# A change to a kernel

A Trainium2 kernel in raw Bass. Each change is traced through the code before it is run; then its result is given, and at the end why.

## The inputs

From the reference program:

~~~python
D_MODEL = 2048
BATCH = 1
SEQ = 256
DEPTH = 1
DEC_BATCH = 8
DEC_SEQ = 4
PAST_LEN = 2048
PAGE_SIZE = 128
N_MIXERS = 4
D_MIX = D_MODEL
D_GROUP = D_MIX // N_MIXERS
N_SUB = 4
D_SUB = D_GROUP // N_SUB
N_PROJ = 8
CONV_A_W = 31
POOL_WINDOWS = (2, 4, 8, 16)
POOL_BUF = max(POOL_WINDOWS) - 1
SCONV_W = 3
CHUNK = 128
D_FF = int(math.ceil(D_MODEL * 8 / 3 / 256) * 256)
EPS = 1e-6
kernel_name = "hybrid_conv_pool_sconv_sgu_decoder_step"
_drawn_inputs = setup_inputs
def setup_inputs(seed: int = 0) -> dict:
    key = jax.random.key(seed)
    ks = jax.random.split(key, 32)
    f32 = jnp.float32
    nrm = lambda k, shape, s: jax.random.normal(k, shape, f32) * s
    return {
        "x_prompt": nrm(ks[0], (BATCH, SEQ, D_MODEL), 1.0),
        "x_sample": nrm(ks[1], (DEC_BATCH, DEC_SEQ, D_MODEL), 1.0),
        "state_conv_a": nrm(ks[2], (DEPTH, DEC_BATCH, CONV_A_W - 1, D_GROUP), 0.5),
        "state_pool": nrm(ks[3], (DEPTH, DEC_BATCH, POOL_BUF, D_GROUP), 1.0),
        "state_sconv": nrm(ks[4], (DEPTH, DEC_BATCH, SCONV_W - 1, D_GROUP), 0.5),
        "norm_mix_g": 1.0 + nrm(ks[5], (DEPTH, D_MODEL), 0.05),
        "w_in": nrm(ks[6], (DEPTH, D_MODEL, N_PROJ * D_GROUP), D_MODEL ** -0.5),
        "conv_a_w": nrm(ks[7], (DEPTH, CONV_A_W, D_GROUP), CONV_A_W ** -0.5),
        "conv_a_b": nrm(ks[8], (DEPTH, D_GROUP), 0.02),
        "ln_a_g": 1.0 + nrm(ks[9], (DEPTH, D_GROUP), 0.05),
        "ln_a_b": nrm(ks[10], (DEPTH, D_GROUP), 0.02),
        "pool_w": nrm(ks[11], (DEPTH, N_SUB, D_SUB, D_SUB), D_SUB ** -0.5),
        "pool_scale": 1.0 + nrm(ks[12], (DEPTH, D_GROUP), 0.1),
        "sconv_w": nrm(ks[13], (DEPTH, SCONV_W, D_GROUP), SCONV_W ** -0.5),
        "sgu_ln_g": 1.0 + nrm(ks[14], (DEPTH, D_GROUP), 0.05),
        "sgu_ln_b": nrm(ks[15], (DEPTH, D_GROUP), 0.02),
        "sgu_w": nrm(ks[16], (DEPTH, N_SUB, CHUNK, CHUNK), CHUNK ** -0.5),
        "sgu_b": 1.0 + nrm(ks[17], (DEPTH, N_SUB, CHUNK), 0.05),
        "out_norm_g": 1.0 + nrm(ks[18], (DEPTH, D_MIX), 0.05),
        "w_out": nrm(ks[19], (DEPTH, D_MIX, D_MODEL), D_MIX ** -0.5),
        "norm_ffn_g": 1.0 + nrm(ks[20], (DEPTH, D_MODEL), 0.05),
        "w_gate": nrm(ks[21], (DEPTH, D_MODEL, D_FF), D_MODEL ** -0.5),
        "w_up": nrm(ks[22], (DEPTH, D_MODEL, D_FF), D_MODEL ** -0.5),
        "w_down": nrm(ks[23], (DEPTH, D_FF, D_MODEL), D_FF ** -0.5),
        "final_norm_g": 1.0 + nrm(ks[24], (D_MODEL,), 0.05),
    }
def setup_inputs(seed=0):
    import zlib
    import numpy as np
    out = dict(_drawn_inputs(seed))
    spreads = {}
    factors = {'conv_a_b': 3.422, 'ln_a_b': 7.105, 'sgu_ln_b': 2.856, 'sgu_b': 4.098}
    for name, (base, spread) in spreads.items():
        noise = np.random.default_rng([zlib.crc32(name.encode()), seed]).standard_normal(out[name].shape)
        drawn = base * np.exp(spread * noise) if base else spread * noise
        out[name] = __import__('jax').numpy.asarray(drawn.astype(out[name].dtype))
    for name, factor in factors.items():
        out[name] = (out[name] * factor).astype(out[name].dtype)
    return out
~~~

## The kernel

This version passes the check below. Parts that the changes do not touch are left out, as marked.

~~~python
from contextlib import ExitStack
import concourse.bass as bass
from concourse import mybir
from concourse.alu_op_type import AluOpType as ALU
ACT = mybir.ActivationFunctionType
F32 = mybir.dt.float32
F32R = mybir.dt.float32r
P = 128
D = 2048
KD = D // P
SEQ = 256
NB, NS = 8, 4
T = SEQ + NB * NS
GRP = 512
NG = GRP // P
F = 5632
NF = F // GRP
CW = 31
PW = 15
SW = 3
EPS = 1e-6
TK = 2
TILE = TK * GRP
RING = 4
BANKS = 6
XQ = 8
AHEAD = RING - 1
GA, GS = CW - 1 + SEQ, CW - 1 + NS
PA, PS = PW + SEQ, PW + NS
CA, CS = SW - 1 + SEQ, SW - 1 + NS
GL, PL, CL = GA + NB * GS, PA + NB * PS, CA + NB * CS
A_VAL, A_GATE, POOL, C_H, C_B, C_C, D_U, D_V = range(8)
STRIPS = [A_GATE, A_VAL, POOL, D_V, D_U, C_H, C_C, C_B]
MIX_A, MIX_B, MIX_C, MIX_D = range(4)
OUT_ORDER = [MIX_B, MIX_D, MIX_A, MIX_C]
PER = D // (TK * P)
T_IN = 0
T_OUT = T_IN + len(STRIPS) * PER
T_G0 = T_OUT + (D // GRP) * PER
T_U0 = T_G0 + PER
T_LOOP = T_U0 + PER
PER_DN = GRP // (TK * P)
BODY = 2 * PER + (D // GRP) * PER_DN
T_END = T_LOOP + (NF - 1) * BODY
TILES = T_END + (D // GRP) * PER_DN
S_OUT = len(STRIPS)
S_G0 = S_OUT + D // GRP
S_U0 = S_G0 + 1
S_LOOP = S_U0 + 1
S_BODY = 2 + D // GRP
S_END = S_LOOP + (NF - 1) * S_BODY
S_ALL = S_END + D // GRP
assert XQ == PER
assert S_BODY * NG % BANKS == 0 and BODY % RING == 0
VECS = [("norm_mix_g", KD), ("conv_a_b", NG), ("ln_a_g", NG), ("ln_a_b", NG), ("pool_scale", NG),
        ("sgu_ln_g", NG), ("sgu_ln_b", NG), ("out_norm_g", KD), ("norm_ffn_g", KD), ("final_norm_g", KD),
        ("sconv_w", SW * NG), ("conv_a_w", CW * NG)]
VROW, NV = {}, 0
for _name, _rows in VECS:
    VROW[_name] = NV
    NV += _rows
NORM = {n: i for i, n in enumerate(["s1", "b_rms", "d_var", "d_rms", "a_var", "a_rms", "c_rms", "s2", "s3"])}
TAKEN = {n: ("var_ready", i + 1) for n, i in NORM.items()}
TAKEN.update({"d_mean": ("d_cent", NG), "a_mean": ("a_cent", NG)})
TAKEN.update({f"b{n}": ("b_out", n + 1) for n in range(NG)})
TAKEN.update({f"vt{n}": ("vt_ready", n + 1) for n in range(3)})
TAKEN.update({f"z{n}": ("d_out", n + 1) for n in range(NG)})
MISC = ["s1", "b0", "b1", "b2", "b3", "b_rms", "d_mean", "d_var", "vt0", "vt1", "vt2", "z0", "z1", "z2", "z3",
        "a_mean", "d_rms", "a_var", "a_rms", "c_rms", "s2", "s3"]
MISC_AT = {name: i for i, name in enumerate(MISC)}
TAPS = {16: 2, 17: 2, 18: 2, 19: 2, 20: 2, 21: 2, 22: 2, 28: 2, 29: 2, 30: 1, 37: 1, 40: 2,
        42: 1, 43: 2, 44: 2, 45: 1, 46: 1, 48: 2}
YP = (2 * NG, NG)
WARM = 10
FOLDED = (1, 2)
PARTS = (slice(0, 160), slice(160, T))
CG = 2
VG = NG - 2
assert sum(TAPS.values()) == CW
DR, AM = 50, 49
VAR_AT = {6: "s1", 35: "b_rms", 38: "d_var", DR + 1: "d_rms", AM + 4: "a_var", AM + 11: "a_rms", 66: "c_rms",
          T_G0 + 4: "s2"}
IN_PAIR = ("b_rms", "a_var", "a_rms")
def full_at(strip, n):
    return (NG - 1) * strip + n + 1
def use_of(strip, n):
    return NG * strip + n
def hybrid_step(nc, a, o):
    ctx = ExitStack()
    with ctx:
        def sb(name, cols, dt=F32):
            return ctx.enter_context(nc.sbuf_tensor(name, [P, cols], dt))
        def sem(name):
            return ctx.enter_context(nc.semaphore(name))
        def blocks(t, n=NG):
            return t.rearrange("p (n t) -> p n t", n=n)
# ... lines 97 to 100 left out
        wh, wl = sb("wh", RING * TILE, F32R), sb("wl", RING * TILE, F32R)
        X = blocks(x_sb[:, :], KD)
        XH, XL = blocks(xh_sb[:, :], KD), blocks(xl_sb[:, :], KD)
        MH, ML = blocks(mh_sb[:, :], KD), blocks(ml_sb[:, :], KD)
        NT = NG * T
        T0, T1, T2, T4 = (blocks(sb(f"work{i}", NT)[:, :]) for i in range(4))
        vt = sb("vt", 3 * GRP)[:, :].rearrange("p (c d) -> p c d", c=3)
        g_sb, p_sb, c_sb = sb("g_sb", NG * GL), sb("p_sb", NG * PL), sb("c_sb", NG * CL)
        G, PP, C = blocks(g_sb[:, :]), blocks(p_sb[:, :]), blocks(c_sb[:, :])
        SG = blocks(g_sb[:, 0:NT])
        HU = blocks(p_sb[:, 0:NT])
        sq_sb = sb("sq_sb", NT)
        SQ = blocks(sq_sb[:, :])
        pair = sb("pair", 3 * T)
        V_SUM = blocks(pair[:, 0:2 * T], 2)
        S_A, S_B = pair[:, 0:PL], pair[:, PL:2 * PL]
        norm0 = sb("norm0", 3 * T)
        SETS = [[t[:, i * T:(i + 1) * T] for i in range(3)] for t in (norm0, pair)]
        s_bc = sb("s_bc", T)
        s2_bc = sb("s2_bc", T)
        sum_sq, one_sq = sb("sum_sq", T), sb("one_sq", T)
        prod, prod_s = one_sq[:, 0:SEQ], sum_sq[:, 0:NG * NB * NS]
        ident, ones, ones_d, ones_g = (sb(n, P) for n in ("ident", "ones", "ones_d", "ones_g"))
# ... lines 124 to 130 left out
        WT, BD = blocks(wt[:, :]), blocks(bd[0:NB * NS, :])
        PWV, BROW = blocks(pw[:, :]), blocks(brow[0:1, :])
        def v(name, b):
            return vec[:, VROW[name] + b:VROW[name] + b + 1]
        def tap(k, b):
            return v("conv_a_w", k * NG + b)
        def halves(buf, b, width, first, at, n):
            prompt = buf[:, b, at:at + first]
            sample = buf[:, b, width:].rearrange("p (s r) -> p s r", s=NB)[:, :, at:at + n]
            return prompt, sample
        def g_at(b, k):
            return halves(G, b, GA, SEQ, k, NS)
        def p_at(b, k):
            return halves(PP, b, PA, SEQ, k, NS)
        def c_at(b, k):
            return halves(C, b, CA, SEQ, k, NS)
        def two(t):
            return t[:, 0:SEQ], t[:, SEQ:T].rearrange("p (s r) -> p s r", s=NB)
        def square_of(b):
            return (T1, T2, T4, SQ)[b // NG][:, b % NG, :]
        def last_square(b):
            return (T0, HU, SG, SQ)[b // NG][:, b % NG, :]
        def gained(b):
            return (T1, T2, T4, T0)[b // NG][:, b % NG, :]
        bank = [ctx.enter_context(nc.psum_tensor(f"bank{i}", [P, 512], F32)) for i in range(BANKS + 2)]
# ... lines 156 to 160 left out
        hi_ready, lo_ready, tile_used = sem("hi_ready"), sem("lo_ready"), sem("tile_used")
        banks_full, banks_free = sem("banks_full"), sem("banks_free")
        misc_full, b_out, vt_ready = sem("misc_full"), sem("b_out"), sem("vt_ready")
        x_hi, x_lo, y_hi, y_lo = sem("x_hi"), sem("x_lo"), sem("y_hi"), sem("y_lo")
        const_ready, pads_ready, bd_zero, masked = (sem(n) for n in ("const_ready", "pads_ready", "bd_zero", "masked"))
        sums, pool_chain, dve_chain, act_chain = (sem(n) for n in ("sums", "pool_chain", "dve_chain", "act_chain"))
        var_ready, sd_ready, r_ready = sem("var_ready"), sem("sd_ready"), sem("r_ready")
        gate_sig, glu_ready, conv_done = sem("gate_sig"), sem("glu_ready"), sem("conv_done")
        pin_ready, cin_ready, pooled = sem("pin_ready"), sem("cin_ready"), sem("pooled")
        d_cent, d_unit, vn_ready, d_out = sem("d_cent"), sem("d_unit"), sem("vn_ready"), sem("d_out")
        a_cent, a_unit, a_act, a_out = sem("a_cent"), sem("a_unit"), sem("a_act"), sem("a_out")
        squares, x_squares = sem("squares"), sem("x_squares")
        d_rms_ready, a_rms_ready, sums_dve, x_folded = (sem(n) for n in (
            "d_rms_ready", "a_rms_ready", "sums_dve", "x_folded"))
        halved, quartered = sem("halved"), sem("quartered")
        block_sum, short_done = sem("block_sum"), sem("short_done")
        scaled = [sem(f"scaled{m}") for m in range(4)]
        mix_hi, mix_lo = [sem(f"mix_hi{m}") for m in range(4)], [sem(f"mix_lo{m}") for m in range(4)]
        conv_s_prod, conv_s_done, conv_p_prod, conv_p_done = (sem(n) for n in (
            "conv_s_prod", "conv_s_done", "conv_p_prod", "conv_p_done"))
        ffn_silu, ffn_scaled = sem("ffn_silu"), sem("ffn_scaled")
        ffn_sig, h_hi, h_lo = sem("ffn_sig"), sem("h_hi"), sem("h_lo")
        a_stored, b_stored, v_stored, c_stored = (sem(n) for n in ("a_stored", "b_stored", "v_stored", "c_stored"))
        last_sq, y_ready, y_stored = sem("last_sq"), sem("y_ready"), sem("y_stored")
        y_gained, s_final, y_pool = sem("y_gained"), sem("s_final"), sem("y_pool")
        SEMS = {"b_out": b_out, "vt_ready": vt_ready, "var_ready": var_ready, "d_cent": d_cent, "a_cent": a_cent, "d_out": d_out}
        def w_rows(w, row, col):
            return w[row:row + TK * P, col:col + GRP].rearrange("(k p) n -> p k n", k=TK)
# ... lines 189 to 202 left out
        def loop_source(g, j):
            if j < PER or j >= BODY - PER:
                w, kt = (a["w_gate"], j) if j < PER else (a["w_up"], j - (BODY - PER))
                return w[kt * TK * P:(kt + 1) * TK * P, bass.ds(g * GRP + GRP, GRP)].rearrange("(k p) n -> p k n", k=TK)
            s, kt = divmod(j - PER, PER_DN)
            return w_down_rows(g, kt)[:, :, s * GRP:(s + 1) * GRP]
        def w_down_rows(g, kt):
            return a["w_down"][bass.ds(g * GRP + kt * TK * P, TK * P), :].rearrange("(k p) n -> p k n", k=TK)
        def slot(buf, t):
            return buf[:, (t % RING) * TILE:(t % RING + 1) * TILE]
        class Chain:
            def __init__(self, eng, s):
                self.eng, self.s, self.n = eng, s, 0
            def __call__(self, ins):
                self.n += 1
                ins.then_inc(self.s, 1)
                self.eng.wait_ge(self.s, self.n)
        def misc_bank(name):
            return bank[BANKS + MISC_AT[name] % 2]
        block = ctx.enter_context(nc.Block())
        @block.sync
        def _(sp):
            def load(t, src, lo_count, landed_in):
                if lo_count is not None:
                    sp.wait_ge(lo_ready, lo_count)
                sp.dma_start(slot(raw, t).rearrange("p (k n) -> p k n", k=TK), src).then_inc(raw_landed[landed_in], 16)
            for t in range(T_LOOP):
                if t < XQ:
                    bs = slice(t * TK, (t + 1) * TK)
                    sp.dma_start(X[:, bs, :], a["x"][:, bs, :]).then_inc(x_landed[t], 16)
                if t == 0:
                    for k, landed in ((0, first_landed), (1, raw_landed[0])):
                        sp.dma_start(raw[:, k * GRP:(k + 1) * GRP], tile_source(0)[:, k, :]).then_inc(landed, 16)
                else:
                    load(t, tile_source(t), t - RING + 1 if t >= RING else None, t % RING)
                if t == XQ:
                    sp.dma_start(WT, a["sgu_wt"]).then_inc(sgu_landed, 16)
                    for buf, width, name in ((G, GA, "hist_a"), (PP, PA, "hist_p"), (C, CA, "hist_c")):
                        sp.dma_start(buf[:, :, width:], a[name]).then_inc(hist_landed, 16)
                    sp.dma_start(PWV, a["pool_w"].rearrange("g c d -> c g d")).then_inc(mats_landed, 16)
                    sp.dma_start(brow[0:1, :], a["sgu_b"].rearrange("(u g) i -> u (g i)", u=1)).then_inc(mats_landed, 16)
            with sp.Fori(0, NF - 1) as g:
                for j in range(BODY):
                    t = T_LOOP + j
                    load(t, loop_source(g, j), g * BODY + (t - RING + 1), t % RING)
            for t in range(T_END, TILES):
                load(t, tile_source(t), t - RING + 1, t % RING)
            for i, h in enumerate(PARTS):
                for m in range(YP[i] // NG, KD // NG):
                    sp.wait_ge(y_ready, i * (KD - YP[0]) // NG + m - YP[i] // NG + 1)
                    bs = slice(m * NG, (m + 1) * NG)
                    sp.dma_start(o["y"][:, bs, h], X[:, bs, h]).then_inc(y_stored, 16)
                for m in range(YP[i] // NG):
                    sp.wait_ge(y_pool, i * YP[0] + m * NG + NG)
                    bs = slice(m * NG, (m + 1) * NG)
                    sp.dma_start(o["y"][:, bs, h], X[:, bs, h]).then_inc(y_stored, 16)
            sp.wait_ge(y_stored, 16 * len(PARTS) * (KD // NG))
            sp.wait_ge(a_stored, 16)
            sp.wait_ge(b_stored, 16)
            sp.wait_ge(v_stored, 16)
            sp.wait_ge(c_stored, 16)
        @block.gpsimd
        def _(pool):
# ... lines 266 to 269 left out
            pool.memset(ones[:, :], 1.0).then_inc(const_ready, 1)
            pool.memset(ones_d[:, :], 1.0 / D).then_inc(const_ready, 1)
            pool.memset(ones_g[:, :], 1.0 / GRP).then_inc(const_ready, 1)
            pool.memset(bd[0:NB * NS, :], 0.0).then_inc(bd_zero, 1)
            pool.memset(G[:, :, 0:CW - 1], 0.0).then_inc(pads_ready, 1)
            pool.memset(PP[:, :, 0:PW], 0.0).then_inc(pads_ready, 1)
            pool.memset(C[:, :, 0:SW - 1], 0.0).then_inc(pads_ready, 1)
            for t in range(PW):
                last = pool.memset(inv[:, t:t + 1], 1.0 / (t + 1))
            last.then_inc(pads_ready, 1)
            def sum_squares(b, last):
                if b == 0:
                    chain(pool.tensor_tensor(sum_sq[:, :], X[:, b, :], X[:, b, :], ALU.mult))
                    return
                chain(pool.tensor_tensor(one_sq[:, :], X[:, b, :], X[:, b, :], ALU.mult))
                ins = pool.tensor_tensor(sum_sq[:, :], sum_sq[:, :], one_sq[:, :], ALU.add)
                if b == last:
                    ins.then_inc(sums, 1)
                else:
                    chain(ins)
            for b in range(1, KD):
                if b == KD - 1 or b // NG in FOLDED and b % NG >= 2:
                    continue
                pool.wait_ge(*((x_folded, FOLDED.index(b // NG) + 1) if b // NG in FOLDED else (x_squares, b + 1)))
                ins = pool.tensor_tensor(sum_sq[:, :], square_of(0) if b == 1 else sum_sq[:, :], square_of(b), ALU.add)
                if b == KD - 2:
                    ins.then_inc(sums, 1)
                else:
                    chain(ins)
            pool.wait_ge(sgu_landed, 16)
            pool.affine_select(out=WT, in_=WT, compare_op=ALU.is_ge, fill=0.0, base=0,
                               pattern=[[0, NG], [1, P]], channel_multiplier=-1).then_inc(masked, 1)
            gs = G[:, :, GA:].rearrange("p b (s r) -> p b s r", s=NB)
            ys = T1[:, :, SEQ:].rearrange("p b (s r) -> p b s r", s=NB)
            ps = prod_s.rearrange("p (b s r) -> p b s r", b=NG, s=NB)
            pool.wait_ge(misc_full, MISC_AT["s1"] + 1)
            pool.wait_ge(vec_landed, 16)
            pool.wait_ge(banks_free, use_of(1, NG - 1) + 1)
            pool.wait_ge(hist_landed, 48)
            for b in range(NG):
                pool.tensor_scalar(ys[:, b], gs[:, b, :, 0:NS], tap(0, b), v("conv_a_b", b), ALU.mult,
                                   ALU.add).then_inc(conv_s_done, 1)
            for i, b in enumerate(range(NG - 1, VG - 1, -1)):
                acc = T1[:, b, 0:SEQ]
                for k in range(CW):
                    src, at = G[:, b, k:k + SEQ], i * CW + k
                    if k == 0:
                        pool.tensor_scalar(acc, src, tap(0, b), v("conv_a_b", b), ALU.mult, ALU.add).then_inc(conv_p_done, 1)
                        continue
                    with_samples = i == 0
                    pool.wait_ge(conv_p_done, at - 1 if k == 1 and i else at)
                    if with_samples:
                        w = vec[:, VROW["conv_a_w"] + k * NG:VROW["conv_a_w"] + (k + 1) * NG]
# ... lines 323 to 326 left out
                    if with_samples:
                        pool.wait_ge(conv_s_prod, k)
                        pool.tensor_tensor(ys, ys, ps, ALU.add).then_inc(conv_s_done, 1)
                    pool.wait_ge(conv_p_prod, at - i)
                    pool.wait_ge(conv_p_done, at)
                    pool.tensor_tensor(acc, acc, prod, ALU.add).then_inc(conv_p_done, 1)
            def block_sums(before, prior):
                pool.wait_ge(squares, before + 2)
                pool.wait_ge(misc_full, MISC_AT[prior] + 1)
                chain(pool.tensor_tensor(one_sq[:, :], SQ[:, 0, :], SQ[:, 1, :], ALU.add))
                for b in range(2, NG):
                    pool.wait_ge(squares, before + b + 1)
                    ins = pool.tensor_tensor(one_sq[:, :], one_sq[:, :], SQ[:, b, :], ALU.add)
                    if b == NG - 1:
                        ins.then_inc(block_sum, 1)
                    else:
                        chain(ins)
            def scale(m, y, r):
                for b in range(NG):
                    g = v("out_norm_g", m * NG + b).to_broadcast([P, T])
                    chain(pool.tensor_tensor(y[:, b, :], y[:, b, :], r, ALU.mult))
                    pool.tensor_tensor(y[:, b, :], y[:, b, :], g, ALU.mult).then_inc(scaled[m], 1)
# ... lines 349 to 353 left out
            for b in range(NG):
                pool.wait_ge(mix_hi[MIX_D], b + 1)
                pool.tensor_tensor(ML[:, MIX_D * NG + b, :], T4[:, b, :], MH[:, MIX_D * NG + b, :].bitcast(F32),
                                   ALU.subtract).then_inc(mix_lo[MIX_D], 1)
            pool.wait_ge(banks_free, use_of(6, NG - 1) + 1)
            for b in range(NG - CG, NG):
                for k in range(SW):
                    for h in range(2):
# ... lines 362 to 369 left out
                        if h == 1:
                            chain(ins)
                pool.tensor_tensor(T2[:, b, :], T2[:, b, :], s_bc[:, :], ALU.mult).then_inc(short_done, 1)
                if b == NG - CG:
                    block_sums(4 * NG, "a_var")
            pool.wait_ge(a_rms_ready, 1)
            scale(MIX_A, T1, SETS[1][1])
            block_sums(5 * NG, "a_rms")
            for b in range(KD):
                pool.wait_ge(banks_free, use_of(S_OUT + b // NG, b % NG) + 1)
                sum_squares(b, KD - 1)
            pool.wait_ge(misc_full, MISC_AT["s2"] + 1)
            for b in range(1, KD - NG):
                pool.wait_ge(last_sq, b + 1)
                ins = pool.tensor_tensor(sum_sq[:, :], last_square(0) if b == 1 else sum_sq[:, :], last_square(b), ALU.add)
                if b == KD - NG - 1:
                    ins.then_inc(sums, 1)
                else:
                    chain(ins)
            pool.wait_ge(y_gained, KD)
            for i, h in enumerate(PARTS):
                pool.wait_ge(s_final, i + 1)
                for b in range(YP[i]):
                    pool.tensor_tensor(X[:, b, h], gained(b)[:, h], s_bc[:, h], ALU.mult).then_inc(y_pool, 1)
        @block.scalar
        def _(act):
            chain = Chain(act, act_chain)
            act.dma_start(vec[:, :], a["vec"]).then_inc(vec_landed, 16)
            def hi(t, landed, used):
                act.wait_ge(raw_landed[t % RING], landed)
                if used is not None:
                    act.wait_ge(tile_used, used)
                act.activation(slot(wh, t), slot(raw, t), ACT.Copy).then_inc(hi_ready, 1)
            def hi_at(t):
                if t < TILES:
                    hi(t, 16 * (t // RING + 1), t - RING + 1 if t >= RING else None)
            def square(src, ready, count, prior=None):
                act.wait_ge(ready, count)
                if prior is not None:
                    act.wait_ge(misc_full, MISC_AT[prior] + 1)
                for b in range(NG):
                    act.activation(SQ[:, b, :], src[:, b, :], ACT.Square).then_inc(squares, 1)
            def root(k):
                act.wait_ge(var_ready, k + 1)
                s = SETS[k in [NORM[name] for name in IN_PAIR]]
                act.activation(s[1], s[0], ACT.Sqrt).then_inc(sd_ready, 1)
            def mixer_hi(m, src):
                for b in range(NG):
                    act.wait_ge(scaled[m], b + 1)
                    act.activation(MH[:, m * NG + b, :], src[:, b, :], ACT.Copy).then_inc(mix_hi[m], 1)
            def table(func):
                act.activation(scrap[:, :], ones[:, 0:1], func)
# ... lines 422 to 424 left out
            def x_part(q):
                act.wait_ge(x_landed[q], 16)
                for b in range(q * TK, (q + 1) * TK):
                    act.activation(XH[:, b, :], X[:, b, :], ACT.Copy, scale=v("norm_mix_g", b)).then_inc(x_hi, 1)
# ... lines 429 to 436 left out
            for t in range(T_LOOP):
# ... lines 438 to 517 left out
                if T_OUT < t <= T_G0 and t % PER == 0:
                    for b in range((t - T_OUT) // PER * NG - NG, (t - T_OUT) // PER * NG):
                        act.wait_ge(banks_free, use_of(S_OUT + b // NG, b % NG) + 1)
                        act.activation(XH[:, b, :], X[:, b, :], ACT.Copy, scale=v("norm_ffn_g", b)).then_inc(y_hi, 1)
                if t == T_U0:
                    for b in range(NG):
                        act.wait_ge(banks_free, use_of(S_G0, b) + 1)
                        act.activation(T0[:, b, :], SG[:, b, :], ACT.Sigmoid).then_inc(ffn_sig, 1)
            def hidden_hi(count):
                for b in range(NG):
                    act.wait_ge(banks_free, count + b + 1)
                    act.activation(MH[:, b, :], HU[:, b, :], ACT.Copy).then_inc(h_hi, 1)
            hidden_hi(use_of(S_U0, 0))
            with act.Fori(0, NF - 1) as g:
                for j in range(BODY):
                    t = T_LOOP + j + AHEAD
                    hi(t, g * (16 * BODY // RING) + 16 * (t // RING + 1), g * BODY + (t - RING + 1))
                    if j == PER:
                        for b in range(NG):
                            act.wait_ge(banks_free, g * (S_BODY * NG) + (use_of(S_LOOP, b) + 1))
                            act.activation(T0[:, b, :], SG[:, b, :], ACT.Sigmoid).then_inc(ffn_sig, 1)
                    if j == BODY - 1:
                        hidden_hi(g * (S_BODY * NG) + use_of(S_LOOP + S_BODY - 1, 0))
            def last_squares(m):
                for b in range(m * NG, m * NG + NG):
                    act.wait_ge(banks_free, use_of(S_END, b) + 1)
                    act.activation(last_square(b), X[:, b, :], ACT.Square).then_inc(last_sq, 1)
            def gain(m):
                for b in range(m * NG, m * NG + NG):
                    act.activation(gained(b), X[:, b, :], ACT.Copy, scale=v("final_norm_g", b)).then_inc(y_gained, 1)
            table(ACT.Sqrt)
            for t in range(T_END, TILES):
                hi_at(t + AHEAD)
                if t > T_END and (t - T_END) % PER_DN == 0:
                    last_squares((t - T_END) // PER_DN - 1)
                    gain((t - T_END) // PER_DN - 1)
            last_squares(KD // NG - 1)
            for i, h in enumerate(PARTS):
                act.wait_ge(var_ready, len(NORM) + i)
                act.activation(SETS[0][1][:, h], SETS[0][0][:, h], ACT.Sqrt).then_inc(sd_ready, 1)
            act.wait_ge(sums, 3)
            gain(KD // NG - 1)
        @block.vector
        def _(dve):
            chain = Chain(dve, dve_chain)
            taps_done = [0]
            def lo(t, count):
                dve.wait_ge(hi_ready, count)
                dve.tensor_tensor(slot(wl, t), slot(raw, t), slot(wh, t).bitcast(F32), ALU.subtract).then_inc(lo_ready, 1)
            def lo_at(t):
                if t < TILES:
                    lo(t, t + 1)
            def strip_block(strip, n, last_tile):
                if n < NG - 1:
                    dve.wait_ge(banks_full, full_at(strip, n))
                else:
                    dve.wait_ge(tile_used, last_tile + 1)
                return bank[use_of(strip, n) % BANKS]
            def in_block(strip, n):
                return strip_block(strip, n, (strip + 1) * PER - 1)
            def x_part(q):
                for b in range(q * TK, (q + 1) * TK):
                    dve.wait_ge(x_hi, b + 1)
                    dve.scalar_tensor_tensor(out=XL[:, b, :], in0=X[:, b, :], scalar=v("norm_mix_g", b),
                                             in1=XH[:, b, :].bitcast(F32), op0=ALU.mult, op1=ALU.subtract).then_inc(x_lo, 1)
            def var_out(name, k_set=0):
                dve.wait_ge(misc_full, MISC_AT[name] + 1)
                dve.tensor_scalar(SETS[k_set][0], misc_bank(name)[:, 0:T], EPS, None, ALU.add).then_inc(var_ready, 1)
            def inv_root(k, dst, k_set=0, cols=slice(0, T), final=None):
                var, r, t = (x[:, cols] for x in SETS[k_set])
                dst = dst[:, cols]
                dve.wait_ge(sd_ready, k + 1)
                chain(dve.reciprocal(r, r))
                chain(dve.tensor_tensor(t, r, r, ALU.mult))
                chain(dve.scalar_tensor_tensor(out=t, in0=t, scalar=-0.5, in1=var, op0=ALU.mult, op1=ALU.mult))
                ins = dve.scalar_tensor_tensor(out=dst, in0=t, scalar=1.5, in1=r, op0=ALU.add, op1=ALU.mult)
                if final is not None:
                    ins.then_inc(final, 1)
                    dve.wait_ge(final, 1 + max(k - NORM["s3"], 0))
                else:
                    chain(ins)
            def fold(dst, src, i):
                dve.tensor_tensor(dst[:, 0:2, :], src[:, 0:2, :], src[:, 2:4, :], ALU.add).then_inc(halved, 1)
                dve.wait_ge(halved, i)
                dve.tensor_tensor(dst[:, 0, :], dst[:, 0, :], dst[:, 1, :], ALU.add).then_inc(quartered, 1)
            def scale_mixer(m, y, k, k_set=0):
                r = SETS[k_set][1]
                inv_root(k, r, k_set)
                for b in range(NG):
                    dve.scalar_tensor_tensor(out=y[:, b, :], in0=y[:, b, :], scalar=v("out_norm_g", m * NG + b),
                                             in1=r, op0=ALU.mult, op1=ALU.mult).then_inc(scaled[m], 1)
            def mixer_lo(m, y):
                for b in range(NG):
                    dve.wait_ge(mix_hi[m], b + 1)
                    dve.tensor_tensor(ML[:, m * NG + b, :], y[:, b, :], MH[:, m * NG + b, :].bitcast(F32),
                                      ALU.subtract).then_inc(mix_lo[m], 1)
# ... lines 614 to 656 left out
            def residual(b, src):
                dve.tensor_tensor(X[:, b, :], src[:, 0:T], X[:, b, :], ALU.add).then_inc(banks_free, 1)
            def hidden(n, src):
                dve.tensor_tensor(HU[:, n, :], src[:, 0:T], SG[:, n, :], ALU.mult).then_inc(banks_free, 1)
            def hidden_lo(b, count):
                dve.wait_ge(h_hi, count)
                dve.tensor_tensor(ML[:, b, :], HU[:, b, :], MH[:, b, :].bitcast(F32), ALU.subtract).then_inc(h_lo, 1)
            def silu(count):
                for n in range(NG):
                    dve.wait_ge(ffn_sig, count + n + 1)
                    dve.tensor_tensor(SG[:, n, :], SG[:, n, :], T0[:, n, :], ALU.mult).then_inc(ffn_silu, 1)
                for n in range(NG):
                    dve.wait_ge(ffn_silu, count + n + 1)
                    dve.tensor_tensor(SG[:, n, :], SG[:, n, :], s_bc[:, :], ALU.mult).then_inc(ffn_scaled, 1)
# ... lines 671 to 680 left out
            for t in range(T_LOOP):
# ... lines 682 to 692 left out
                if t in FOLDED:
                    W = (T1, T2, T4)[t]
# ... lines 695 to 825 left out
            with dve.Fori(0, NF - 1) as g:
                def loop_block(i, n, j):
                    if n < NG - 1:
                        dve.wait_ge(banks_full, g * ((NG - 1) * S_BODY) + full_at(S_LOOP + i, n))
                    else:
                        dve.wait_ge(tile_used, g * BODY + (T_LOOP + j + 1))
                    return bank[use_of(S_LOOP + i, n) % BANKS]
                for j in range(BODY):
# ... lines 834 to 836 left out
                    if j == PER - 1:
                        for n in range(NG):
                            src = loop_block(0, n, j)
                            dve.tensor_tensor(SG[:, n, :], src[:, 0:T], s_bc[:, :], ALU.mult).then_inc(banks_free, 1)
                    if PER < j < BODY - PER and j % PER_DN == PER_DN - 1:
                        s = (j - PER) // PER_DN
# ... lines 843 to 847 left out
                        dve.wait_ge(ffn_scaled, g * NG + 2 * NG)
                        for n in range(NG):
                            hidden(n, loop_block(S_BODY - 1, n, j))
                            if n % TK == TK - 1:
                                for m in range(n - TK + 1, n + 1):
                                    hidden_lo(m, g * NG + (NG + m + 1))
                        lo(t, g * BODY + (t + 1))
            for t in range(T_END, TILES):
                lo_at(t + AHEAD)
                if (t - T_END) % PER_DN == PER_DN - 1:
                    s = (t - T_END) // PER_DN
                    for n in range(NG):
                        residual(s * NG + n, strip_block(S_END + s, n, t))
            dve.wait_ge(last_sq, KD - NG + 2)
            dve.tensor_tensor(one_sq[:, :], SQ[:, 0, :], SQ[:, 1, :], ALU.add).then_inc(sums_dve, 1)
            dve.wait_ge(misc_full, MISC_AT["s3"] + 1)
            for h in PARTS:
                dve.tensor_scalar(SETS[0][0][:, h], misc_bank("s3")[:, h], EPS, None, ALU.add).then_inc(var_ready, 1)
            for i, h in enumerate(PARTS):
                inv_root(NORM["s3"] + i, s_bc[:, :], cols=h, final=s_final)
                s_all = s_bc[:, h].unsqueeze(1).to_broadcast([P, NG, h.stop - h.start])
                for m in range(YP[i] // NG, KD // NG):
                    bs = slice(m * NG, (m + 1) * NG)
                    dve.wait_ge(y_gained, (m + 1) * NG)
                    dve.tensor_tensor(X[:, bs, h], (T1, T2, T4, T0)[m][:, :, h], s_all, ALU.mult).then_inc(y_ready, 1)
        @block.tensor
        def _(pe):
            def into(name):
                i = MISC_AT[name]
                if i >= 2:
                    s, count = TAKEN[MISC[i - 2]]
                    pe.wait_ge(SEMS[s], count)
                return misc_bank(name)
            def mean_of(name, ready, src):
                M = into(name)
                pe.wait_ge(*ready)
                pe.matmul(M[:, 0:T], ones_g[:, :], src, start=True, stop=True).then_inc(misc_full, 1)
            def turn(name, parts):
                for out, in_ in parts:
                    k = in_.shape[0]
                    last = pe.transpose(out, in_, ident[0:k, 0:k])
                last.then_inc(misc_full, 1)
            def products(t, banks, moving, first, last, free_count, moving_ready=None):
                W_H, W_L = (slot(x, t).rearrange("p (k n) -> p k n", k=TK) for x in (wh, wl))
                if moving_ready is not None:
                    pe.wait_ge(*moving_ready)
                for n in range(NG):
                    if first and not (isinstance(free_count, int) and free_count + n <= 0):
                        pe.wait_ge(banks_free, free_count + n)
                    for k in range(TK):
                        hi_, lo_ = moving(k)
                        cols = slice(n * P, (n + 1) * P)
                        pe.matmul(banks[n][:, 0:T], W_H[:, k, cols], hi_, start=(first and k == 0), stop=False)
                        pe.matmul(banks[n][:, 0:T], W_H[:, k, cols], lo_, start=False, stop=False)
                        mm = pe.matmul(banks[n][:, 0:T], W_L[:, k, cols], hi_, start=False, stop=(last and k == TK - 1))
                    if last and n < NG - 1:
                        mm.then_inc(banks_full, 1)
                mm.then_inc(tile_used, 1)
            def strip_banks(strip):
                return [bank[use_of(strip, n) % BANKS] for n in range(NG)]
            def tile(t, strip, kt, tiles, xh, xl, base, moving_ready=None):
                pe.wait_ge(lo_ready, t + 1)
                products(t, strip_banks(strip), lambda k: (xh[:, base + k, :], xl[:, base + k, :]), kt == 0,
                         kt == tiles - 1, use_of(strip, 0) - BANKS + 1, moving_ready)
# ... lines 912 to 914 left out
            for k in range(TK):
                pe.wait_ge(*((first_lo, 1) if k == 0 else (lo_ready, 1)))
                pe.wait_ge(x_lo, k + 1)
                for n in range(NG):
# ... lines 919 to 922 left out
                    mm = pe.matmul(out, w_l, XH[:, k, :], start=False, stop=False)
            mm.then_inc(tile_used, 1)
            for t in range(1, T_LOOP):
                if t < T_OUT:
# ... lines 927 to 930 left out
                    m, half = OUT_ORDER[kt // 2], kt % 2
                    tile(t, S_OUT + s, kt, PER, MH, ML, m * NG + half * TK,
                         (mix_lo[m], half * TK + TK) if s == 0 else None)
                else:
                    s, kt = divmod(t - T_G0, PER)
                    tile(t, S_G0 + s, kt, PER, XH, XL, kt * TK, (y_lo, kt * TK + TK) if s == 0 else None)
                if t == 5:
                    M = into("s1")
                    pe.wait_ge(const_ready, 4)
                    pe.wait_ge(sums, 1)
                    pe.matmul(M[:, 0:T], ones_d[:, :], sum_sq[:, :], start=True, stop=False)
                    pe.wait_ge(x_squares, KD)
                    pe.matmul(M[:, 0:T], ones_d[:, :], square_of(KD - 1), start=False, stop=True).then_inc(misc_full, 1)
                if 28 <= t <= 29:
                    for b in (0, 1) if t == 28 else (2, 3):
                        M = into(f"b{b}")
                        pe.wait_ge(pooled, b + 1)
                        if b == 0:
                            pe.wait_ge(mats_landed, 32)
                        pe.matmul(M[:, 0:T], PWV[:, b, :], T2[:, b, :], start=True, stop=True).then_inc(misc_full, 1)
                if t == 33:
                    mean_of("b_rms", (quartered, 1), SQ[:, 0, :])
                    mean_of("d_mean", (quartered, 2), V_SUM[:, 0, :])
                if t == 37:
                    mean_of("d_var", (quartered, 3), SQ[:, 0, :])
# ... lines 956 to 960 left out
                if t in (44, 46):
# ... lines 962 to 964 left out
                    for b in (0, 1) if t == 44 else (2, 3):
# ... lines 966 to 972 left out
                        bias = BROW[:, b, 0:NS].unsqueeze(1).to_broadcast([1, NB, NS])
                        pe.matmul(out, ones[0:1, :], bias, start=False, stop=True).then_inc(misc_full, 1)
                if t == AM:
                    M = into("a_mean")
# ... lines 977 to 979 left out
                    for b in range(NG):
                        last = pe.matmul(M[:, 0:T], ones_g[:, :], T1[:, b, :], start=(b == 0), stop=(b == NG - 1))
                    last.then_inc(misc_full, 1)
                if t == DR:
                    mean_of("d_rms", (block_sum, 1), one_sq[:, :])
# ... lines 985 to 990 left out
                if t == T_G0 + 3:
                    M = into("s2")
                    pe.wait_ge(sums, 2)
                    pe.matmul(M[:, 0:T], ones_d[:, :], sum_sq[:, :], start=True, stop=True).then_inc(misc_full, 1)
            with pe.Fori(0, NF - 1) as g:
                for j in range(BODY):
                    t = T_LOOP + j
                    down = PER <= j < BODY - PER
                    if down:
                        i, kt = (j - PER) // PER_DN + 1, (j - PER) % PER_DN
                        tiles, xh, xl, base = PER_DN, MH, ML, kt * TK
                    else:
                        i, kt = (0, j) if j < PER else (S_BODY - 1, j - (BODY - PER))
                        tiles, xh, xl, base = PER, XH, XL, kt * TK
                    pe.wait_ge(lo_ready, g * BODY + (t + 1))
                    products(t, strip_banks(S_LOOP + i), lambda k: (xh[:, base + k, :], xl[:, base + k, :]), kt == 0,
                             kt == tiles - 1, g * (NG * S_BODY) + (use_of(S_LOOP + i, 0) - BANKS + 1),
                             (h_lo, g * NG + NG) if j == PER else None)
            for t in range(T_END, TILES):
                s, kt = divmod(t - T_END, PER_DN)
                tile(t, S_END + s, kt, PER_DN, MH, ML, kt * TK, (h_lo, (NF - 1) * NG + kt * TK + TK) if s == 0 else None)
            M = into("s3")
            pe.wait_ge(sums, 3)
            pe.matmul(M[:, 0:T], ones_d[:, :], sum_sq[:, :], start=True, stop=False)
            pe.wait_ge(last_sq, KD - 1)
            pe.matmul(M[:, 0:T], ones_d[:, :], SQ[:, NG - 2, :], start=False, stop=False)
            pe.wait_ge(sums_dve, 1)
            pe.matmul(M[:, 0:T], ones_d[:, :], one_sq[:, :], start=False, stop=False)
            pe.wait_ge(last_sq, KD)
            pe.matmul(M[:, 0:T], ones_d[:, :], SQ[:, NG - 1, :], start=False, stop=True).then_inc(misc_full, 1)
def kernel(**inputs):
    import numpy as np
    import concourse.bacc as bacc
    from concourse.bass_utils import run_bass_kernel_spmd
    def rows(name):
        return np.asarray(inputs[name]).reshape(-1, P).T
    def history(name, width, new):
        h = np.asarray(inputs[name])[0].reshape(NB, width, NG, P).transpose(3, 2, 0, 1)
        return np.pad(h, ((0, 0), (0, 0), (0, 0), (0, new))).reshape(P, NG, NB * (width + new))
    tokens = np.concatenate([np.asarray(inputs["x_prompt"])[0], np.asarray(inputs["x_sample"]).reshape(NB * NS, D)])
    host = {
        "x": tokens.reshape(T, KD, P).transpose(2, 1, 0),
        "vec": np.concatenate([rows(name) for name, _ in VECS], axis=1),
        "hist_a": history("state_conv_a", CW - 1, NS),
        "hist_p": history("state_pool", PW, NS),
        "hist_c": history("state_sconv", SW - 1, NS),
        "sgu_wt": np.asarray(inputs["sgu_w"])[0].transpose(2, 0, 1),
    }
    for name in ("w_in", "w_out", "w_gate", "w_up", "w_down", "pool_w", "sgu_b"):
        host[name] = np.asarray(inputs[name])[0]
    shapes = {"y": (P, KD, T), "a": (P, NG, GL - SEQ), "p": (P, NG, PL - SEQ), "c": (P, NG, CL - SEQ),
              "v": (P, NG, NB * NS)}
    nc = bacc.Bacc("TRN2", target_bir_lowering=False, num_devices=1)
    arrays, ins = {}, {}
    for name, x in host.items():
        x = np.ascontiguousarray(x)
        arrays[f"in_{name}"] = x
        ins[name] = nc.dram_tensor(f"in_{name}", x.shape, mybir.dt.from_np(x.dtype), kind="ExternalInput").ap()
    outs = {n: nc.dram_tensor(f"out_{n}", s, F32, kind="ExternalOutput").ap() for n, s in shapes.items()}
    hybrid_step(nc, ins, outs)
    got = run_bass_kernel_spmd(nc, [arrays], core_ids=[0]).results[0]
    y = got["out_y"].transpose(2, 1, 0).reshape(T, D)
    def state(x, kept):
        def last(r):
            r = r[..., -kept:]
            return np.ascontiguousarray(r.transpose(2, 3, 1, 0).reshape(1, -1, kept, GRP))
        return last(x[:, :, None, :kept]), last(x[:, :, kept:].reshape(P, NG, NB, -1))
    new_a, new_p, new_c = (state(got[f"out_{n}"], k) for n, k in (("a", CW - 1), ("p", PW), ("c", SW - 1)))
    chunk_v = got["out_v"].transpose(2, 1, 0).reshape(1, NB, NS, GRP)
    return (np.ascontiguousarray(y[:SEQ]).reshape(1, SEQ, D), np.ascontiguousarray(y[SEQ:]).reshape(NB, NS, D),
            *new_a, *new_p, *new_c, np.ascontiguousarray(chunk_v))
~~~

## The check

Each version is built for the chip and then run in the instruction-level simulator with its race detector on. The run must end, and the outputs must be finite and agree with the reference within bounds. A version can fail by a data race, a semaphore race, a deadlock, NaN or inf, wrong values, a read of memory that it has not written, or a refusal by the build. The simulator fills memory that was never written with NaN and refuses most reads of bytes that still belong to an earlier tile.

## Change 1, to the kernel above

~~~diff
--- before.py
+++ after.py
@@ -68,10 +68,10 @@
 MISC = ["s1", "b0", "b1", "b2", "b3", "b_rms", "d_mean", "d_var", "vt0", "vt1", "vt2", "z0", "z1", "z2", "z3",
         "a_mean", "d_rms", "a_var", "a_rms", "c_rms", "s2", "s3"]
 MISC_AT = {name: i for i, name in enumerate(MISC)}
-TAPS = {16: 2, 17: 2, 18: 2, 19: 2, 20: 2, 21: 2, 22: 2, 28: 2, 29: 2, 30: 1, 37: 1, 40: 2,
-        42: 1, 43: 2, 44: 2, 45: 1, 46: 1, 48: 2}
+TAPS = {16: 2, 17: 2, 18: 2, 19: 2, 20: 2, 21: 2, 22: 2, 28: 2, 29: 2, 30: 2, 33: 1, 37: 1, 40: 2,
+        42: 1, 43: 2, 44: 2, 45: 1, 46: 1}
 YP = (2 * NG, NG)
-WARM = 10
+WARM = 9
 FOLDED = (1, 2)
 PARTS = (slice(0, 160), slice(160, T))
 CG = 2
@@ -173,6 +173,7 @@
         d_rms_ready, a_rms_ready, sums_dve, x_folded = (sem(n) for n in (
             "d_rms_ready", "a_rms_ready", "sums_dve", "x_folded"))
         halved, quartered = sem("halved"), sem("quartered")
+        last_full, last_free = sem("last_full"), sem("last_free")
         block_sum, short_done = sem("block_sum"), sem("short_done")
         scaled = [sem(f"scaled{m}") for m in range(4)]
         mix_hi, mix_lo = [sem(f"mix_hi{m}") for m in range(4)], [sem(f"mix_lo{m}") for m in range(4)]
@@ -219,6 +220,10 @@
                 self.eng.wait_ge(self.s, self.n)
         def misc_bank(name):
             return bank[BANKS + MISC_AT[name] % 2]
+        LAST = [[bank[use_of(S_ALL - 1, n) % BANKS] for n in range(NG)],
+                bank[BANKS:] + [bank[(use_of(S_ALL - 1, 0) - BANKS + NG + n) % BANKS] for n in range(2)]]
+        SUMS = LAST[0][0:2]
+        assert BANKS == NG + 2
         block = ctx.enter_context(nc.Block())
         @block.sync
         def _(sp):
@@ -288,11 +293,11 @@
                 else:
                     chain(ins)
             for b in range(1, KD):
-                if b == KD - 1 or b // NG in FOLDED and b % NG >= 2:
+                if b >= KD - 2 or b // NG in FOLDED and b % NG >= 2:
                     continue
                 pool.wait_ge(*((x_folded, FOLDED.index(b // NG) + 1) if b // NG in FOLDED else (x_squares, b + 1)))
                 ins = pool.tensor_tensor(sum_sq[:, :], square_of(0) if b == 1 else sum_sq[:, :], square_of(b), ALU.add)
-                if b == KD - 2:
+                if b == KD - 3:
                     ins.then_inc(sums, 1)
                 else:
                     chain(ins)
@@ -386,7 +391,7 @@
                     ins.then_inc(sums, 1)
                 else:
                     chain(ins)
-            pool.wait_ge(y_gained, KD)
+            pool.wait_ge(y_gained, KD - NG)
             for i, h in enumerate(PARTS):
                 pool.wait_ge(s_final, i + 1)
                 for b in range(YP[i]):
@@ -551,12 +556,18 @@
                 if t > T_END and (t - T_END) % PER_DN == 0:
                     last_squares((t - T_END) // PER_DN - 1)
                     gain((t - T_END) // PER_DN - 1)
-            last_squares(KD // NG - 1)
+            for i, h in enumerate(PARTS):
+                for n in range(NG):
+                    act.wait_ge(last_free, i * NG + n + 1)
+                    act.activation(SQ[:, n, h], X[:, KD - NG + n, h], ACT.Square).then_inc(last_sq, 1)
             for i, h in enumerate(PARTS):
                 act.wait_ge(var_ready, len(NORM) + i)
-                act.activation(SETS[0][1][:, h], SETS[0][0][:, h], ACT.Sqrt).then_inc(sd_ready, 1)
-            act.wait_ge(sums, 3)
-            gain(KD // NG - 1)
+                act.activation(SETS[i][1][:, h], SETS[i][0][:, h], ACT.Sqrt).then_inc(sd_ready, 1)
+                if i == 0:
+                    act.wait_ge(sums, 3)
+                for n in range(NG):
+                    act.activation(T0[:, n, h], X[:, KD - NG + n, h], ACT.Copy,
+                                   scale=v("final_norm_g", KD - NG + n)).then_inc(y_gained, 1)
         @block.vector
         def _(dve):
             chain = Chain(dve, dve_chain)
@@ -857,19 +868,39 @@
                 if (t - T_END) % PER_DN == PER_DN - 1:
                     s = (t - T_END) // PER_DN
                     for n in range(NG):
-                        residual(s * NG + n, strip_block(S_END + s, n, t))
-            dve.wait_ge(last_sq, KD - NG + 2)
-            dve.tensor_tensor(one_sq[:, :], SQ[:, 0, :], SQ[:, 1, :], ALU.add).then_inc(sums_dve, 1)
-            dve.wait_ge(misc_full, MISC_AT["s3"] + 1)
-            for h in PARTS:
-                dve.tensor_scalar(SETS[0][0][:, h], misc_bank("s3")[:, h], EPS, None, ALU.add).then_inc(var_ready, 1)
-            for i, h in enumerate(PARTS):
-                inv_root(NORM["s3"] + i, s_bc[:, :], cols=h, final=s_final)
+                        if s < KD // NG - 1:
+                            residual(s * NG + n, strip_block(S_END + s, n, t))
+            def last_residual(i):
+                for n in range(NG):
+                    dve.wait_ge(last_full, i * NG + n + 1)
+                    x = X[:, KD - NG + n, PARTS[i]]
+                    dve.tensor_tensor(x, LAST[i][n][:, PARTS[i]], x, ALU.add).then_inc(last_free, 1)
+            def last_variance(i):
+                dve.wait_ge(misc_full, MISC_AT["s3"] + i + 1)
+                dve.tensor_scalar(SETS[i][0][:, PARTS[i]], SUMS[i][:, PARTS[i]], EPS, None,
+                                  ALU.add).then_inc(var_ready, 1)
+            def last_scale(i, m):
+                h, bs = PARTS[i], slice(m * NG, (m + 1) * NG)
                 s_all = s_bc[:, h].unsqueeze(1).to_broadcast([P, NG, h.stop - h.start])
-                for m in range(YP[i] // NG, KD // NG):
-                    bs = slice(m * NG, (m + 1) * NG)
+                if m < KD // NG - 1:
                     dve.wait_ge(y_gained, (m + 1) * NG)
-                    dve.tensor_tensor(X[:, bs, h], (T1, T2, T4, T0)[m][:, :, h], s_all, ALU.mult).then_inc(y_ready, 1)
+                else:
+                    dve.wait_ge(y_gained, KD - NG + (i + 1) * NG)
+                dve.tensor_tensor(X[:, bs, h], (T1, T2, T4, T0)[m][:, :, h], s_all, ALU.mult).then_inc(y_ready, 1)
+            last_residual(0)
+            dve.wait_ge(last_sq, KD)
+            h = PARTS[0]
+            chain(dve.tensor_tensor(SQ[:, 0:2, h], SQ[:, 0:2, h], SQ[:, 2:4, h], ALU.add))
+            dve.tensor_tensor(SQ[:, 0, h], SQ[:, 0, h], SQ[:, 1, h], ALU.add).then_inc(sums_dve, 1)
+            last_residual(1)
+            last_variance(0)
+            inv_root(NORM["s3"], s_bc[:, :], 0, PARTS[0], s_final)
+            last_scale(0, 2)
+            last_variance(1)
+            last_scale(0, 3)
+            inv_root(NORM["s3"] + 1, s_bc[:, :], 1, PARTS[1], s_final)
+            for m in range(YP[1] // NG, KD // NG):
+                last_scale(1, m)
         @block.tensor
         def _(pe):
             def into(name):
@@ -940,6 +971,7 @@
                     pe.wait_ge(sums, 1)
                     pe.matmul(M[:, 0:T], ones_d[:, :], sum_sq[:, :], start=True, stop=False)
                     pe.wait_ge(x_squares, KD)
+                    pe.matmul(M[:, 0:T], ones_d[:, :], square_of(KD - 2), start=False, stop=False)
                     pe.matmul(M[:, 0:T], ones_d[:, :], square_of(KD - 1), start=False, stop=True).then_inc(misc_full, 1)
                 if 28 <= t <= 29:
                     for b in (0, 1) if t == 28 else (2, 3):
@@ -1006,18 +1038,45 @@
                     products(t, strip_banks(S_LOOP + i), lambda k: (xh[:, base + k, :], xl[:, base + k, :]), kt == 0,
                              kt == tiles - 1, g * (NG * S_BODY) + (use_of(S_LOOP + i, 0) - BANKS + 1),
                              (h_lo, g * NG + NG) if j == PER else None)
-            for t in range(T_END, TILES):
+            for t in range(T_END, TILES - PER_DN):
                 s, kt = divmod(t - T_END, PER_DN)
                 tile(t, S_END + s, kt, PER_DN, MH, ML, kt * TK, (h_lo, (NF - 1) * NG + kt * TK + TK) if s == 0 else None)
-            M = into("s3")
-            pe.wait_ge(sums, 3)
-            pe.matmul(M[:, 0:T], ones_d[:, :], sum_sq[:, :], start=True, stop=False)
-            pe.wait_ge(last_sq, KD - 1)
-            pe.matmul(M[:, 0:T], ones_d[:, :], SQ[:, NG - 2, :], start=False, stop=False)
-            pe.wait_ge(sums_dve, 1)
-            pe.matmul(M[:, 0:T], ones_d[:, :], one_sq[:, :], start=False, stop=False)
-            pe.wait_ge(last_sq, KD)
-            pe.matmul(M[:, 0:T], ones_d[:, :], SQ[:, NG - 1, :], start=False, stop=True).then_inc(misc_full, 1)
+            for i, h in enumerate(PARTS):
+                if i == 1:
+                    pe.wait_ge(var_ready, NORM["s2"] + 1)
+                    pe.wait_ge(banks_free, use_of(S_ALL - 1, 0))
+                for kt in range(PER_DN):
+                    t = TILES - PER_DN + kt
+                    if i == 0:
+                        pe.wait_ge(lo_ready, t + 1)
+                    for n in range(NG):
+                        if i == 0 and kt == 0:
+                            pe.wait_ge(banks_free, use_of(S_ALL - 1, n) - BANKS + 1)
+                        out = LAST[i][n][:, h]
+                        for k in range(TK):
+                            at = k * GRP + n * P
+                            w_h, w_l = (slot(x, t)[:, at:at + P] for x in (wh, wl))
+                            x_h, x_l = (x[:, kt * TK + k, h] for x in (MH, ML))
+                            pe.matmul(out, w_h, x_h, start=(kt == 0 and k == 0), stop=False)
+                            pe.matmul(out, w_h, x_l, start=False, stop=False)
+                            mm = pe.matmul(out, w_l, x_h, start=False, stop=(kt == PER_DN - 1 and k == TK - 1))
+                        if kt == PER_DN - 1:
+                            mm.then_inc(last_full, 1)
+                        if i == 1 and kt == PER_DN - 1 and n == 1:
+                            M = SUMS[0]
+                            pe.wait_ge(last_free, 1)
+                            pe.wait_ge(sums, 3)
+                            pe.matmul(M[:, PARTS[0]], ones_d[:, :], sum_sq[:, PARTS[0]], start=True, stop=False)
+                            pe.wait_ge(sums_dve, 1)
+                            pe.matmul(M[:, PARTS[0]], ones_d[:, :], SQ[:, 0, PARTS[0]], start=False,
+                                      stop=True).then_inc(misc_full, 1)
+            h, M = PARTS[1], SUMS[1]
+            pe.wait_ge(last_free, 2)
+            pe.matmul(M[:, h], ones_d[:, :], sum_sq[:, h], start=True, stop=False)
+            for n in range(NG):
+                pe.wait_ge(last_sq, KD + n + 1)
+                last = pe.matmul(M[:, h], ones_d[:, :], SQ[:, n, h], start=False, stop=(n == NG - 1))
+            last.then_inc(misc_full, 1)
 def kernel(**inputs):
     import numpy as np
     import concourse.bacc as bacc
~~~

### Trace

1. Hunks.
- `TAPS`: tile 30 goes to 2, `33: 1` is added, `48: 2` is removed. `WARM` goes 10 to 9.
- New semaphores `last_full`, `last_free`.
- `LAST`, `SUMS`: PSUM banks for the last strip, per token part.
- Pool `s1` sum skips b=14,15; `sums` moves to b=13.
- Pool final wait `y_gained` 16 becomes 12.
- ACT: last squares and gains per part; Sqrt on `SETS[i]`.
- DVE: last strip residual per part, fold of `SQ`, variance from `SUMS[i]`.
- PE: one more `s1` matmul; last strip split by `PARTS`, with variance matmuls.

2. Constants. KD=16, NG=4, PER=8, PER_DN=2, T=288. S_LOOP=14, S_BODY=6, S_END=74, S_ALL=78. `use_of(77,0)`=308, and 308%6=2. LAST[0] = banks 2,3,4,5. LAST[1] = banks 6,7, then (308-6+4+n)%6 = 0,1. SUMS = banks 2,3. The eight banks are distinct.

3. `TAPS`: seven 2s =14, then +2+2+2=20, +1+1=22, +2=24, +1+2+2+1+1=31 = CW, so the assert holds. conv_taps and the use of `WARM` are left out, so their placement at t=33 cannot be traced. The printed lines show no fault from it.

4. `s1`. Pool visits b=1,2,3,4,5,8,9,12,13; b=13 is not folded (13//4=3) and raises `sums`. PE reads `square_of(14)`=SQ[:,2] and SQ[:,3] after `x_squares`>=16. Later writers of SQ: the first misc group to raise `misc_full` is this one, on its last matmul, and the Trainium skill, TensorE page, states that matmuls complete in program order, so that increment also covers the new read. All 16 blocks are counted once.

5. Strip-77 banks, part 0. PE waits `banks_free`>=303+n; bank 2 last held use 302, freed by increment 303. Part 1 waits `banks_free`>=308, covering uses 306,307 in banks 0,1. DVE now stops `residual` at s=2, so the count ends at 308: reachable. Banks 6,7: `s2` (index 20, bank 6) is freed by `var_ready`>=8, and `c_rms` (bank 7) by 7. Weights of tiles TILES-2,-1 stay in their slots, since no later `hi` exists; `lo_ready` is waited in part 0. `tile_used` for those tiles has no waiter left: `hi_at` waits at most TILES-4. `MH`/`ML` were covered by `h_lo` at s=0.

6. SUMS[0] in bank 2. Could PE write it while DVE reads? `pe.wait_ge(last_free, 1)` follows the DVE read of LAST[0][0]. DVE's later reads touch banks 3,4,5,6,7,0,1 only, until `last_variance(0)` waits `misc_full`>=22 (21 earlier groups plus one). `start=True` clears bits in bank 2 alone, while the open groups sit in banks 0,1. SUMS[1] in bank 3 follows `last_free`>=2, and DVE reads it after `misc_full`>=23. The DVE reads of LAST[1][n] follow `last_full` 5..8, and PE writes other banks by then.

7. Deadlock test. PE at i=1,kt=1,n=1 has issued `last_full` 1..6 and needs `last_free` 1, `sums` 3, `sums_dve`. DVE `last_residual(0)` needs `last_full` 1..4. ACT squares part 0 on `last_free` 1..4, giving `last_sq` 13..16; DVE folds and raises `sums_dve`. Is target 1 right? The old code also used one increment and target 1. `sums` 3 needs `last_sq` 12, raised in the ACT loop. ACT then blocks on `last_free` 5..8, supplied by `last_residual(1)`, which needs `last_full` 7,8, issued after the variance matmuls. `last_variance(0)` gives `var_ready` 9; ACT Sqrt gives `sd_ready` 9 = k+1 with k=8. `last_scale(0,2)` needs `y_gained` 12. `last_variance(1)` needs `last_sq` 17..20, issued before the Sqrt. `last_scale(0,3)` needs 16, from part-0 gains; (1,3) needs 20. `y_ready` order (0,2),(0,3),(1,1..3) gives counts 1..5; SP waits i*2+m-YP[i]//4+1 = 1,2,3,4,5. No cycle.

8. SQ. ACT writes SQ[:,n,part 0]; DVE folds in place after `last_sq`>=16, with a `chain` between the two adds. PE reads SQ[:,0,0:160] after `sums_dve`. ACT's part-1 squares write columns 160:288, disjoint from the fold. PE reads them after `last_sq`>=17+n. Earlier SQ users (block sums, `c_rms`) precede `misc_full` for `s2`, long before through `var_ready` 8. Pool's `last_square(b)` for b≤11 uses T0, HU, SG, never SQ.

9. T0. Pool reads `last_square(0..3)`=T0; ACT's gain writes T0 after `act.wait_ge(sums, 3)` at i=0, which also precedes i=1 on the queue. Pool's final loop reads `gained(b)` for b<8 (T1,T2), covered by `y_gained`>=12.

10. X[:,12:16]. DVE writes on `last_free`; ACT reads after waiting counts up to 8, before both gains. DVE's `last_scale(i,3)` overwrites after `y_gained` 16 or 20, raised by the gains that read it. The part's squares completed earlier, through `last_sq`, PE and `misc_full`. For blocks 0..11, `gain(m)` runs at t=T_END+2,+4,+6, giving 12. Is the square's read of X[:,4:8] or X[:,0:8] done before the overwrite? `sums` 3 follows `last_sq` 12, then PE, `misc_full` 22, DVE, `s_final`: ordered for Pool and DVE. In `last_residual`, the read of X[12..15] follows the loop's DVE residual writes; these raised `banks_free`, which PE waited to 303+, then `last_full`.

11. SETS[1] = `pair`, written anew at columns 160:288 of each third. Earlier users include Pool's `scale(MIX_A, T1, SETS[1][1])`, `V_SUM`, `S_A`/`S_B`. Pool's reads precede `scaled`, then `mix_hi`, `mix_lo`, PE's out strips, and so `last_full`; the chained first multiply is the one reading r. SETS[1][0] is written by `last_variance(1)` before the Sqrt (`var_ready` 10 = 9+1); SETS[1][1] by the Sqrt before `sd_ready` 10; `t` is written before being read. SETS[0] part 0 follows `s2`'s inv_root, whose steps are chained on DVE. `s_final` waits 1, then 2; `s_bc` parts are disjoint.

12. Semaphore values. `last_full` comes from PE only, `last_free` from DVE only, each count in fixed order. `var_ready` 9 and 10: 10 is issued after `inv_root` waited `sd_ready` 9, which follows ACT's wait for 9. `misc_full` 22 is waited before 23 matters, both from PE in order. `y_gained`>=12 on Pool is met by a single producer. Each DVE op has at most one PSUM input; column offsets 160 fp32 are element-aligned, and the float32r slices have even widths 160 and 128. `sum_sq` holds b=0..11; adding SQ's four blocks gives all 16 per part.

13. No fault was found in the printed lines. The riskiest new access is the `start=True` matmul into SUMS[0], bank 2, which reuses LAST[0][0]; `pe.wait_ge(last_free, 1)` closes it, and `misc_full`>=22 guards the read. The remaining risk lies in the moved taps at t=30 and 33, whose lines are left out. The forecast is a pass.

Verdict before the run: it passes the check (chance of passing: 77 in 100).

### Result

The version passed the check.

## Why change 1 passed

A near version failed with a data race:

~~~text
PsumBankConflict: PSUM bank conflict (core 0): DVE READ(bank2) and the earlier PE WRITE(bank2) both use PSUM bank 2, partitions 0-31, and nothing orders them: the earlier instruction is PE instruction #8705 and engine DVE is only synchronized with PE instructions through #8686.
Prior Instruction I-7151 :  PE Matmult out=[dt.float32@bank2_set+160:[[512, 128], [1, 128]]] in=[dt.float32r@mh_sb_set+160:[[4608, 128], [1, 128]], dt.float32r@wh_set+2048:[[4096, 128], [1, 128]]] start_tensor_calc=True stop_tensor_calc=False tile_size=(128, 128) tile_position=(0, 0) 
[cut]
~~~

From that version to this one (the hunks that bear on the fault; 2 others are left out):

~~~diff
--- before.py
+++ after.py
@@ -221,4 +221,8 @@
         def misc_bank(name):
             return bank[BANKS + MISC_AT[name] % 2]
+        LAST = [[bank[use_of(S_ALL - 1, n) % BANKS] for n in range(NG)],
+                bank[BANKS:] + [bank[(use_of(S_ALL - 1, 0) - BANKS + NG + n) % BANKS] for n in range(2)]]
+        SUMS = LAST[0][0:2]
+        assert BANKS == NG + 2
         block = ctx.enter_context(nc.Block())
         @block.sync
@@ -871,8 +875,8 @@
                     dve.wait_ge(last_full, i * NG + n + 1)
                     x = X[:, KD - NG + n, PARTS[i]]
-                    dve.tensor_tensor(x, bank[use_of(S_ALL - 1, n) % BANKS][:, PARTS[i]], x, ALU.add).then_inc(last_free, 1)
+                    dve.tensor_tensor(x, LAST[i][n][:, PARTS[i]], x, ALU.add).then_inc(last_free, 1)
             def last_variance(i):
                 dve.wait_ge(misc_full, MISC_AT["s3"] + i + 1)
-                dve.tensor_scalar(SETS[i][0][:, PARTS[i]], misc_bank("s3")[:, PARTS[i]], EPS, None,
+                dve.tensor_scalar(SETS[i][0][:, PARTS[i]], SUMS[i][:, PARTS[i]], EPS, None,
                                   ALU.add).then_inc(var_ready, 1)
             def last_scale(i, m):
@@ -1038,6 +1042,8 @@
                 s, kt = divmod(t - T_END, PER_DN)
                 tile(t, S_END + s, kt, PER_DN, MH, ML, kt * TK, (h_lo, (NF - 1) * NG + kt * TK + TK) if s == 0 else None)
-            M = into("s3")
             for i, h in enumerate(PARTS):
+                if i == 1:
+                    pe.wait_ge(var_ready, NORM["s2"] + 1)
+                    pe.wait_ge(banks_free, use_of(S_ALL - 1, 0))
                 for kt in range(PER_DN):
                     t = TILES - PER_DN + kt
@@ -1047,5 +1053,5 @@
                         if i == 0 and kt == 0:
                             pe.wait_ge(banks_free, use_of(S_ALL - 1, n) - BANKS + 1)
-                        out = bank[use_of(S_ALL - 1, n) % BANKS][:, h]
+                        out = LAST[i][n][:, h]
                         for k in range(TK):
                             at = k * GRP + n * P
~~~

The fragile place is the last strip, now split by `PARTS`: DVE's `last_residual(0)` reads part 0 while PE already accumulates part 1. The Trainium skill, PSUM page, states that two engines collide per bank and quadrant even on disjoint columns; the message applies the same rule.

`LAST` keeps them apart. With `use_of(77, 0)` = 308, part 0 goes to banks 2,3,4,5 and part 1 to banks 6,7,0,1, entered after `var_ready` 8 and `banks_free` 308.

In the near version both parts used `bank[use_of(S_ALL - 1, n) % BANKS]`. I-7151 writes `bank2_set+160`, 128 columns, with `start_tensor_calc=True` and `wh_set+2048` (tile 358, slot 2): the first matmul of `i == 1`, n=0. The DVE read is likely `last_residual(0)` at n=0, which waits only for `last_full` 1. Between that increment and I-7151 lie 3 × 6 = 18 matmuls, which fits #8686 and #8705. No line made PE wait for `last_free` there.

The original kernel accumulated each strip block over `0:T` in one bank and reused that bank for a later strip block only after `banks_free`. In the passing version, banks 2 and 3 are rewritten as `SUMS` only after `last_free` 1 and 2; dropping those two waits alone was not run.

The trace in hindsight. The forecast was right. Step 2 decided it, "The eight banks are distinct", with step 5 clearing banks 6,7,0,1 and step 6 ordering the reuse of banks 2 and 3. Step 13 ranked the `SUMS[0]` matmul riskiest; the near version failed instead on part-0 reads against part-1 writes, which the trace closed by the bank list alone, never posing it as a question. Step 3 (taps, `WARM`), the earlier `SQ` users in step 8 and the `V_SUM`, `S_A`, `S_B` users in step 11 rested on left-out lines; the pass settles these for the simulator, not for the chip.

To carry over. When a matmul output is split by columns so that one engine reads one part while TensorE writes the next, compute the bank of each part and check that the banks differ or that a wait orders the two, since disjoint columns of one bank and quadrant still collide.
